# A change to a kernel

A Trainium2 kernel in raw Bass. Each change is traced through the code before it is run; then its result is given, and at the end why.

## The inputs

From the reference program:

~~~python
D_MODEL = 2048
BATCH = 1
SEQ = 256
DEPTH = 2
N_A_LAYERS = DEPTH // 2
N_B_LAYERS = DEPTH - N_A_LAYERS
RWKV_HEAD = 64
RWKV_HEADS = D_MODEL // RWKV_HEAD
D_DECAY_LORA = max(32, int(round(1.8 * D_MODEL ** 0.5 / 32)) * 32)
D_AAA_LORA = max(32, int(round(1.8 * D_MODEL ** 0.5 / 32)) * 32)
D_GATE_LORA = max(32, int(round(0.6 * D_MODEL ** 0.8 / 32)) * 32)
GN_EPS = 64e-5
MOBA_HEAD_DIM = 128
MOBA_HEADS = D_MODEL // MOBA_HEAD_DIM
MOBA_BLOCK = 256
MOBA_TOPK = 3
MOBA_Q_CHUNK = 32
NEG = -1e30
D_FF = ((8 * D_MODEL // 3 + 255) // 256) * 256
ALPHA = (2 * DEPTH) ** 0.25
BETA = (8 * DEPTH) ** -0.25
LN_EPS = 1e-5
kernel_name = "yoco_rwkv7_moba_deepnorm"
_drawn_inputs = setup_inputs
def setup_inputs(seed: int = 0) -> dict:
    key = jax.random.key(seed)
    ks = iter(jax.random.split(key, 40))
    f32 = jnp.float32
    D, F, H, N = D_MODEL, D_FF, RWKV_HEADS, RWKV_HEAD
    A, Bn = N_A_LAYERS, N_B_LAYERS
    HD = MOBA_HEADS * MOBA_HEAD_DIM
    def dense(shape, fan_in, scale=1.0):
        return jax.random.normal(next(ks), shape, f32) * (scale * fan_in ** -0.5)
    def noise(shape, s):
        return jax.random.normal(next(ks), shape, f32) * s
    ratio = jnp.arange(D, dtype=f32) / (D - 1)
    w0_base = -6.0 + 5.0 * ratio ** 0.85 + 0.5
    return {
        "x": jax.random.normal(next(ks), (BATCH, SEQ, D), f32),
        "a_mix": jax.random.uniform(next(ks), (A, 6, D), f32, 0.1, 0.9),
        "a_w_r": dense((A, D, D), D),
        "a_w_k": dense((A, D, D), D),
        "a_w_v": dense((A, D, D), D),
        "a_w_o": dense((A, D, D), D, BETA),
        "a_w0": w0_base[None, :] + noise((A, D), 0.1),
        "a_w1": dense((A, D, D_DECAY_LORA), D, 0.1),
        "a_w2": dense((A, D_DECAY_LORA, D), D_DECAY_LORA, 0.1),
        "a_a0": noise((A, D), 0.1),
        "a_a1": dense((A, D, D_AAA_LORA), D, 0.1),
        "a_a2": dense((A, D_AAA_LORA, D), D_AAA_LORA, 0.1),
        "a_g1": dense((A, D, D_GATE_LORA), D),
        "a_g2": dense((A, D_GATE_LORA, D), D_GATE_LORA),
        "a_k_k": 0.85 + noise((A, D), 0.02),
        "a_k_a": 1.0 + noise((A, D), 0.02),
        "a_r_k": -0.04 + noise((A, H, N), 0.02),
        "a_lnx_w": 1.0 + noise((A, D), 0.02),
        "a_lnx_b": noise((A, D), 0.02),
        "kv_w_k": dense((D, HD), D),
        "kv_w_v": dense((D, HD), D),
        "b_w_q": dense((Bn, D, HD), D),
        "b_w_o": dense((Bn, HD, D), HD, BETA),
        "ffn_w_gate": dense((DEPTH, D, F), D),
        "ffn_w_up": dense((DEPTH, D, F), D),
        "ffn_w_down": dense((DEPTH, F, D), F, BETA),
        "ln1_w": 1.0 + noise((DEPTH, D), 0.02),
        "ln1_b": noise((DEPTH, D), 0.02),
        "ln2_w": 1.0 + noise((DEPTH, D), 0.02),
        "ln2_b": noise((DEPTH, D), 0.02),
    }
def setup_inputs(seed=0):
    import zlib
    import numpy as np
    out = dict(_drawn_inputs(seed))
    spreads = {}
    factors = {'a_w1': 8.0,
     'a_w2': 8.0,
     'a_a0': 5.771,
     'a_a1': 8.0,
     'a_a2': 8.0,
     'a_k_k': 8.0,
     'a_k_a': 8.0,
     'a_r_k': 7.811,
     'a_lnx_w': 8.0,
     'a_lnx_b': 8.0}
    for name, (base, spread) in spreads.items():
        noise = np.random.default_rng([zlib.crc32(name.encode()), seed]).standard_normal(out[name].shape)
        drawn = base * np.exp(spread * noise) if base else spread * noise
        out[name] = __import__('jax').numpy.asarray(drawn.astype(out[name].dtype))
    for name, factor in factors.items():
        out[name] = (out[name] * factor).astype(out[name].dtype)
    return out
~~~

## The kernel

This version passes the check below. Parts that the changes do not touch are left out, as marked.

~~~python
from contextlib import ExitStack
import numpy as np
import concourse.bass as bass
from concourse import mybir
F32 = mybir.dt.float32
F32R = mybir.dt.float32r
ALU = mybir.AluOpType
ACT = mybir.ActivationFunctionType
AX = mybir.AxisListType
P = 128
D = 2048
T = 256
TT = T // P
KT = D // P
NB = 512
NJ = D // NB
FF = 5632
FT = FF // P
# ... lines 19 to 25 stand in the diff
CJ = KT // KC
CF = FT // KC
LR = 96
LG = 256
HD = 64
CHUNK = 64
PAIRS = D // P
GROUPS = PAIRS // 2
EARLY = GROUPS // 2
LATE = GROUPS - EARLY
TURNS = [("value", 4), ("value", 5), ("gate", 0), ("gate", 1), ("value", 6), ("value", 7)] + [("gate", g) for g in range(2, GROUPS)]
UNITS = {"value": KT * TT, "gate": 2 * TT}
SOME = {"sums": 2, "state1": 1, "inner3": 1, "outer3": 1, "outer4": 2, "inner5": 3, "outer5": 4}
FILL = (
    {"inner1": 3, "outer1": 2, "inner2": 2, "state1": 3, "inner3": 2, "outer3": 3, "outer4": 2, "inner5": 3, "outer5": 4},
    SOME,
    {"sums": 2, "state1": 1, "inner3": 1, "outer3": 1, "outer4": 1, "inner5": 4, "outer5": 4},
    SOME,
    SOME,
    {"sums": 2, "state1": 1, "inner3": 1, "outer3": 3, "outer4": 2, "inner5": 3, "outer5": 4},
    {"sums": 4, "state1": 4, "inner3": 2, "outer3": 3, "outer4": 4, "inner5": 3, "outer5": 4},
    {"inner1": 4, "sums": 2, "state1": 2, "inner3": 4, "outer3": 2, "inner4": 2, "outer4": 2, "inner5": 2},
)
WHOLE = 4
ZOUT = [(0, ch) for ch in range(WHOLE, 7)] + [(1, ch) for ch in range(7)] + [(0, 7), (1, 7)]
ZMADE = {4: 1, 5: 2, 6: 3, 0: 4, 1: 5, 2: 6, 3: 7, 7: 8}
STEPS = 8
KEPT = 4
OUT = [(0, ch) for ch in range(5)] + [(1, 0), (0, 5)] + [(1, ch) for ch in range(1, 6)] + [(0, 6), (0, 7), (1, 6), (1, 7)]
LEVELS = 6
RING2 = KT // 2
LORA_BANKS = (4, 2, 6)
XPIECES = (0, 2, 4, 6, 8, 12, 16)
NX = len(XPIECES) - 1
PIECES = (0, 2, 4, 8, 12, 16)
NP = len(PIECES) - 1
HEADS = 16
DEPTH = 2
ALPHA = float((2 * DEPTH) ** 0.25)
LN_EPS = 1e-5
GN_EPS = 64e-5
NEG = -1e30
SCALE = float(P) ** -0.5
DECAY = float(np.exp(-0.5))
C_ID, C_TI, C_IND, C_I64, C_LM, C_AR, C_CAP = np.cumsum(
    [0, P, P, 2, CHUNK, LEVELS * CHUNK, 2 * CHUNK]).tolist()
C_END = C_CAP + 3 * P
def constants():
    i = np.arange(P)
    s, t = i[:, None], i[None, :]
    same = s // CHUNK == t // CHUNK
    c = np.zeros((P, C_END), np.float32)
    c[:, C_ID:C_ID + P] = s == t
    c[:, C_TI:C_TI + P] = np.where(same & (s <= t), -DECAY, 0)
    c[:, C_IND:C_IND + 2] = np.where(s // CHUNK == np.arange(2)[None, :], -DECAY, 0)
    s, t = i[:, None] % CHUNK, np.arange(CHUNK)[None, :]
    c[:, C_I64:C_I64 + CHUNK] = s == t
    for l in range(LEVELS):
        m = 2 ** l
        a, b = (s, t) if l else (t, s)
        c[:, C_LM + l * CHUNK:C_LM + (l + 1) * CHUNK] = (s == t) | ((a // (2 * m) == b // (2 * m)) & (a // m % 2 == 1) & (b // m % 2 == 0))
    c[:, C_AR:C_AR + CHUNK] = s < t
    c[:, C_AR + CHUNK:C_AR + 2 * CHUNK] = s <= t
    s, t = i[:, None], i[None, :]
    cap = np.where(t <= s, 3e38, NEG / SCALE)
    c[:, C_CAP:C_CAP + P] = cap
    c[:, C_CAP + P:C_CAP + 2 * P] = 3e38
    c[:, C_CAP + 2 * P:C_CAP + 3 * P] = cap
    return c
PH = {}
_c = _j = 0
for _name, _jobs, _per in (("proj", 10, CJ), ("wo", NJ, CJ), ("up0", 2 * FB, CJ), ("down0", NJ, CF), ("kvq", 12, CJ),
                           ("ao", NJ, CJ), ("up1", 2 * FB, CJ), ("down1", NJ, CF)):
    assert _c % RING == 0 and _j % 2 == 0
    PH[_name] = (_c, _j)
    _c += _jobs * _per - (WHOLE if _name == "wo" else 0)
    _j += _jobs
CHUNKS = _c
LANDED = {PH[n][0] + RING + e: e for n in ("up0", "kvq", "up1") for e in range(PLAIN)}
class Count:
    def __init__(self, sem):
        self.sem, self.base, self.n = sem, 0, 0
    def up(self, ins):
        ins.then_inc(self.sem, 1)
# ... lines 110 to 119 left out
def trunk(nc, x, rows, rwkv_rows, lora, w, consts, ln_rows, y):
    with ExitStack() as ctx:
# ... lines 122 to 136 left out
        raw = sb("raw", [P, RING, KC, NB])
        with ExitStack() as early:
            rec2 = sb("rec2", [P, 8192], stack=early)
        whi = sb("whi", [P, RING, KC, NB], F32R)
# ... lines 141 to 203 left out
        XT = [tmp(place, 2, 4 * CHUNK) for place in ("rec2", "a2t")]
# ... lines 205 to 218 left out
        rawf = raw[:].rearrange("p s k n -> p s (k n)").rearrange("p s (k n) -> p s k n", k=FK)
        H = carve(common, 0, TT, D)
# ... lines 221 to 225 left out
        land = carve(big, 88 * KB, PLAIN, KC, NB)
# ... lines 227 to 239 left out
        raw_landed = [sem(f"raw_landed{s}") for s in range(RING)]
        hi_done, split_done, chunk_used = sem("hi_done"), sem("split_done"), sem("chunk_used")
# ... lines 242 to 276 left out
        xhat_done, ln_tr, ln_aff, ln_hi, h_done = (sem(n) for n in ("xhat_done", "ln_tr", "ln_aff", "ln_hi", "h_done"))
# ... lines 278 to 283 left out
        def _(sp):
            def chunk(c, s, src):
                if not isinstance(c, int) or c >= RING:
                    sp.wait_ge(split_done, c - (RING - 1))
                sp.dma_start(raw[:, s], src.rearrange("(k p) n -> p k n", p=P)).then_inc(raw_landed[s], 16)
# ... lines 289 to 293 left out
            def stream_first(c0, m, done):
                for ch in range(CJ):
                    rows = m[ch * KC * P:(ch + 1) * KC * P, 0:NB]
                    if c0 + ch in LANDED:
                        s = ch % RING
                        sp.wait_ge(raw_landed[s], (c0 // RING + 1) * 16)
                        sp.wait_ge(chunk_used, done)
                        sp.dma_start(land[:, ch - RING], rows.rearrange("(k p) n -> p k n", p=P)).then_inc(raw_landed[s], 16)
                    else:
                        chunk(c0 + ch, ch % RING, rows)
            def stream_next(c0, m, cs):
                for ch in range(CJ):
                    rows = m[ch * KC * P:(ch + 1) * KC * P, cs]
                    if ch < PLAIN:
                        sp.wait_ge(chunk_used, c0 - CJ + ch + 1)
                        sp.wait_ge(raw_landed[ch], ((c0 + ch) // RING) * 16)
                        sp.dma_start(raw[:, ch], rows.rearrange("(k p) n -> p k n", p=P)).then_inc(raw_landed[ch], 16)
# ... lines 311 to 340 left out
            for n in range(LATE * KT // FK):
                if n == RING:
                    sp.wait_ge(chunk_used, PH["wo"][0])
# ... lines 344 to 347 left out
                if n < RING:
                    sp.wait_ge(split_done, PH["wo"][0] - RING + n + 1)
# ... lines 350 to 354 left out
            for g in range(WHOLE):
                sp.wait_ge(fill_used, LATE * KT // FK - RING + g + 1)
                sp.dma_start(raw[:, g], w["o"][g * KC * P:(g + 1) * KC * P, 0:NB].rearrange("(k p) n -> p k n", p=P)).then_inc(fill_landed[g], 16)
# ... lines 358 to 386 left out
        def _(pool):
# ... lines 388 to 423 left out
            def then(k, ins):
                pstep.up(ins)
# ... lines 426 to 456 left out
            pool.wait_ge(chunk_used, PH["wo"][0])
# ... lines 458 to 480 left out
            pool.wait_ge(chunk_used, PH["wo"][0] + RING)
# ... lines 482 to 495 left out
            load_wb(1, chunk_used, PH["kvq"][0])
# ... lines 497 to 501 left out
            pool.wait_ge(chunk_used, PH["down1"][0])
# ... lines 503 to 508 left out
        def _(pe):
            mm, tr = nc.tensor.matmul, nc.tensor.transpose
            def chunk(c, ch, parity, kt, hi, lo):
                s = (ch + (CF * parity if kt == FT else 0)) % RING
                pe.wait_ge(split_done, c + (ch + 1))
                for k2 in range(KC):
                    k = ch * KC + k2
                    for t in range(TT):
                        o, tok = ps[:, 2 * parity + t, :], slice(t * P, (t + 1) * P)
                        mm(o, hi[:, k, tok], whi[:, s, k2, :], start=(k == 0), stop=False)
                        mm(o, hi[:, k, tok], wlo[:, s, k2, :], start=False, stop=False)
                        last = mm(o, lo[:, k, tok], whi[:, s, k2, :], start=False, stop=(k == kt - 1))
                last.then_inc(chunk_used, 1)
# ... lines 522 to 525 left out
            def last_job(c, u, kt, hi, lo):
                per = kt // KC
                kept = 2 * RING if c + per == CHUNKS else RING
# ... lines 529 to 531 left out
                for t in range(TT):
                    tok = slice(t * P, (t + 1) * P)
                    for ch in range(per - kept, per):
                        s = (ch + (CF if kt == FT else 0)) % RING
                        wh, wl = (held_hi[ch - per + kept], held_lo[ch - per + kept]) if ch < per - RING else (whi[:, s], wlo[:, s])
                        if t == 0:
                            pe.wait_ge(split_done, c + ch + 1)
# ... lines 539 to 543 left out
                        if t == 1:
                            last.then_inc(chunk_used, 1)
# ... lines 546 to 805 left out
            def out_parts(n):
                for _ in range(n):
# ... lines 808 to 811 left out
                    last = mm(ps[:, t, :], zf[:, KC * g + k2, t * P:(t + 1) * P], raw[:, g, k2, :], start=(g == 0 and k2 == 0), stop=False)
# ... lines 813 to 862 left out
                else:
                    z_turned(1, 6)
                inner(s, 5)
                between("inner5")
                if more:
                    products(s + 1, 1)
                else:
                    z_turned(2, 5)
                outer(s, 5)
                between("outer5")
                if more:
                    values(s + 1)
            for n in range(3):
                c, j = n * NJ * CJ, n * NJ
                first_job(c, j // 2, act_ready, n * (KT // KC))
                if n == 2:
                    pe.wait_ge(masks_in, 16)
                    decays(0)
                if n == 0:
                    pe.wait_ge(lora2_copied, 2 * NJ)
                job(c + CJ, j // 2, 1, KT, ahi, alo)
                if n < 2:
                    jobs(c + 2 * CJ, j + 2, NJ - 2, KT, ahi, alo)
            for b in range(2):
                pe.wait_ge(bank_free[b], 6)
            transposes_of(0)
            fill(6)
            for a in range(2):
                products(0, a)
            fill(7)
            values(0)
            fill(7)
            decays(1)
            for s in range(GROUPS):
                slot(s)
            pe.wait_ge(zt_kept, 1)
            z_turned(3, 4)
            pe.wait_ge(zt_kept, 3)
            solutions(GROUPS - 1)
            out_parts(2)
            z_turned(4, 2)
            pe.wait_ge(zt_kept, 4)
            for a in (1, 0):
                chunks_of(GROUPS - 1, a)
            out_parts(2)
            state(GROUPS - 1, 1, lambda: out_parts(1))
            pe.wait_ge(gate_kept, GROUPS)
            z_turned(5, 3)
            out_parts(1)
            state(GROUPS - 1, 2)
            out_parts(2)
            state(GROUPS - 1, 3)
            out_parts(4)
            for q in lq:
                pe.wait_ge(q["y_set"], GROUPS)
            z_turned(6, 6)
            out_parts(4)
            c, j = PH["wo"]
            def z_chunk(e):
                b, ch = ZOUT[e]
                if ch == 0:
                    pe.wait_ge(bank_free[b], j // 2 + 1)
                pe.wait_ge(z_tr_done, ZMADE[ch])
                pe.wait_ge(split_done, c + e + 1)
                for k2 in range(KC):
                    k = ch * KC + k2
                    for t in range(TT):
                        o, tok, s = ps[:, 2 * b + t, :], slice(t * P, (t + 1) * P), e % RING
                        mm(o, ahi[:, k, tok], whi[:, s, k2, :], start=(b == 1 and k == 0), stop=False)
                        mm(o, ahi[:, k, tok], wlo[:, s, k2, :], start=False, stop=False)
                        last = mm(o, alo[:, k, tok], whi[:, s, k2, :], start=False, stop=(k == KT - 1))
                last.then_inc(chunk_used, 1)
            for e in range(len(ZOUT)):
                z_chunk(e)
                if e == 8:
                    z_turned(GROUPS - 1, 5)
            last_two(c + len(ZOUT), j + 2, KT, ahi, alo)
            def normed_job(n, name):
                c, j = PH[name]
# ... lines 942 to 955 stand in the diff
                        last = mm(ps[:, t, :], hF[:, k, tok], raw[:, ch, k2, :], start=(k == 0), stop=False)
                    if t:
                        last.then_inc(chunk_used, 1)
                for b in range(NJ):
                    turned(0, b)
                pe.wait_ge(bank_free[0], j // 2 + 1)
                for ch in range(PLAIN):
                    plain(0, ch)
                for b in range(NJ):
                    turned(1, b)
                for ch in range(PLAIN):
                    plain(1, ch)
                for ch in range(PLAIN, CJ):
                    pe.wait_ge(ln_hi, n * CJ + ch - PLAIN + 1)
                    chunk(c, ch, 0, KT, ahi, alo)
                pe.wait_ge(ln_hi, (n + 1) * CJ)
                job(c + CJ, j // 2, 1, KT, ahi, alo)
            def ffn(layer):
                c0, j0 = PH[f"up{layer}"]
                u0 = layer * FB
                def h_transposes(i):
                    pe.wait_ge(bank_free[1], i + (j0 // 2 + 2 - u0))
                    for f in range(4):
                        for t in range(TT):
                            last = tr(ps[:, 4 + f // 2, (f % 2) * T + t * P:(f % 2) * T + (t + 1) * P], gtmp[:, t, f * P:(f + 1) * P], ident[:])
                    last.then_inc(h_tr, 1)
                normed_job(2 * layer, f"up{layer}")
                with pe.Fori(0, FB - 1) as i:
                    job(i * (2 * CJ) + (c0 + 2 * CJ), i + (j0 // 2 + 1), 0, KT, ahi, alo)
                    h_transposes(i + u0)
                    job(i * (2 * CJ) + (c0 + 3 * CJ), i + (j0 // 2 + 1), 1, KT, ahi, alo)
                    pe.wait_ge(hlo_done, i + (u0 + 1))
                c, j = PH[f"down{layer}"]
                pe.wait_ge(hlo_done, u0 + FB - 1)
                pe.wait_ge(bank_free[0], j // 2 + 1)
                for ch in range(CF):
                    if ch == CF - KC:
                        pe.wait_ge(hlo_done, u0 + FB)
                    chunk(c, ch, 0, FT, hThi, hTlo)
                    if ch == 1:
                        h_transposes(u0 + FB - 1)
                job(c + CF, j // 2, 1, FT, hThi, hTlo)
                last_two(c + 2 * CF, j + 2, FT, hThi, hTlo)
            ffn(0)
            normed_job(1, "kvq")
            jobs(PH["kvq"][0] + 2 * CJ, PH["kvq"][1] + 2, 6, KT, ahi, alo)
            c, j = PH["kvq"][0] + 2 * NJ * CJ, PH["kvq"][1] + 2 * NJ
            job(c, j // 2, 0, KT, ahi, alo)
            def heads_tr(i):
                pe.wait_ge(bank_free[i // 2 % 2], (j + i // 2) // 2 + 2)
                if i >= 2:
                    pe.wait_ge(pt_set, i - 1)
                for h in range(2):
                    hs = slice((2 * i + h) * P, (2 * i + h + 1) * P)
                    for n in range(4):
                        last = tr(ps[:, 4 + h, n * P:(n + 1) * P], (Qn, Kn)[n // 2][:, n % 2, hs], ident[:])
                last.then_inc(qk_tr, 1)
            def scores(i):
                pe.wait_ge(qkt_set, i + 1)
                if i >= 2:
                    pe.wait_ge(o_kept if i - 2 < KEPT else olo_set, i - 1)
                qkt = QKT[i % 2]
                for h in range(2):
                    mm(ps[:, 6 + h, 0:P], qkt[:, h, 0:P], qkt[:, h, 2 * P:3 * P], start=True, stop=True)
                    last = mm(ps[:, 6 + h, P:3 * P], qkt[:, h, P:2 * P], qkt[:, h, 2 * P:4 * P], start=True, stop=True)
                last.then_inc(s_made, 1)
            def probs_tr(i):
                pe.wait_ge(p_normed, i + 1)
                if i + 1 < STEPS:
                    pe.wait_ge(qkt_set, i + 2)
                for h in range(2):
                    for n in range(3):
                        last = tr(ps[:, 4 + h, n * P:(n + 1) * P], Sm[i % 2][:, h, n * P:(n + 1) * P], ident[:])
                last.then_inc(pt_made, 1)
            def heads_out(i):
                pe.wait_ge(pt_set, i + 1)
                if i + 1 < STEPS:
                    pe.wait_ge(s_read, i + 2)
                else:
# ... lines 1035 to 1041 left out
            def out_chunk(e):
# ... lines 1043 to 1046 left out
                pe.wait_ge(split_done, PH["ao"][0] + e + 1)
                for k2 in range(KC):
                    k = ch * KC + k2
                    for t in range(TT):
                        o, tok, s = ps[:, 2 * b + t, :], slice(t * P, (t + 1) * P), e % RING
                        mm(o, ahi[:, k, tok], whi[:, s, k2, :], start=(k == 0), stop=False)
                        mm(o, ahi[:, k, tok], wlo[:, s, k2, :], start=False, stop=False)
                        last = mm(o, alo[:, k, tok], whi[:, s, k2, :], start=False, stop=(k == KT - 1))
                last.then_inc(chunk_used, 1)
# ... lines 1056 to 1091 left out
        def _(act):
            A = nc.scalar.activation
            def split_hi(c, u, n):
                for ch in range(n):
                    s = (c + ch if isinstance(c, int) else ch) % RING
                    act.wait_ge(raw_landed[s], ((c + ch) // RING + 1 if isinstance(c, int) else u + ch // RING + 1) * 16)
                    src = raw[:, s]
                    if isinstance(c, int) and c + ch in LANDED:
                        src = land[:, LANDED[c + ch]]
                        act.wait_ge(chunk_used, c + ch - LANDED[c + ch] - RING)
                    elif not isinstance(c, int) or c + ch >= RING:
                        act.wait_ge(chunk_used, c + (ch - RING + 1))
                    nc.scalar.copy(whi[:, s], src).then_inc(hi_done, 1)
# ... lines 1105 to 1135 left out
            def project(c0, n, dst, col=0):
                with act.Fori(0, n // 2) as i:
                    for b in range(2):
                        split_hi(i * (2 * CJ) + (c0 + b * CJ + RING), i * (2 * CJ // RING) + (c0 + b * CJ + RING) // RING, CJ)
                        act.wait_ge(chunk_used, i * (2 * CJ) + (c0 + (b + 1) * CJ))
# ... lines 1141 to 1152 left out
            def evacuate(c0, b, dst):
                act.wait_ge(chunk_used, c0 + (b + 1) * CJ)
# ... lines 1155 to 1255 left out
                    outer(s, 1, lambda: (keep_gate(3), solutions(s - 1, 0)))
                else:
                    outer(s, 1, (lambda: solutions(s - 1, 0)) if s else None)
                if s and more:
                    own_decays(s + 1)
                outer(s, 2)
                if s == 7:
                    keep_gate(4)
                    keep_gate(5)
                if s in (0, 5):
                    keep({0: 4, 5: 6}[s])
                outer(s, 3)
                if s:
                    outputs(s - 1)
                if s == 7:
                    keep_gate(6)
                if more:
                    turned(s + 1, 0)
                outer(s, 4)
                if s == 7:
                    for g, bank in ((0, 4), (1, 6), (2, 5)):
                        keep_zt(g, bank)
                if s == 2:
                    keep(5)
                if more:
                    turned(s + 1, 1)
                if s == 6:
                    keep(7)
                if s == 2:
                    keep_gate(0)
                outer(s, 5)
                if more:
                    first(s + 1)
                if s in (2, 6):
                    keep_gate({2: 1, 6: 2}[s])
                if more:
                    for a in (1, 0):
                        value_part(s + 1, a)
                if s:
                    squares(s - 1)
                if s + 2 < GROUPS:
                    decays(s + 2)
            keep_zt(3, 4)
            for a in (1, 0):
                solutions(GROUPS - 1, a)
            keep_gate(GROUPS - 1)
            outputs(GROUPS - 1)
            c = PH["wo"][0]
            def z_hi(g, src):
                k = slice(g * KC, (g + 1) * KC)
                if g >= WHOLE:
                    act.wait_ge(z_tr, g + 1)
                nc.scalar.copy(ahi[:, k], src).then_inc(zhi_done, 1)
            def z_bank(bank):
                return ps[:, bank, :].rearrange("p (k t) -> p k t", k=KC)
            z_hi(4, z_bank(2))
            z_hi(5, z_bank(3))
            split_hi(c, 0, 1)
            split_hi(c + 1, 0, 1)
            squares(GROUPS - 1)
            z_hi(6, z_bank(6))
            split_hi(c + 2, 0, 1)
            for g in range(WHOLE):
                z_hi(g, zf[:, KC * g:KC * (g + 1)])
            split_hi(c + 3, 0, 10)
            z_hi(7, z_bank(5))
            split_hi(c + 13, 0, len(ZOUT) + (NJ - 2) * CJ - 13)
            def quiet_jobs(c0, n, kt):
                per = kt // KC
                with act.Fori(0, n // 2 - 1) as i:
                    split_hi(i * (2 * per) + (c0 + RING), i * (2 * per // RING) + (c0 + RING) // RING, 2 * per)
                c = c0 + (n - 2) * per + RING
                split_hi(c, c // RING, 2 * per - RING)
            def norm_affine(n, c0):
                def affine(t):
                    for b in range(NJ):
                        act.wait_ge(ln_tr, (n * TT + t) * NJ + b + 1)
                        for k2 in range(4):
                            k = 4 * b + k2
# ... lines 1335 to 1343 stand in the diff
                nc.scalar.copy(whi[:, PLAIN], raw[:, PLAIN]).then_inc(hi_done, 1)
                affine(1)
            def held_out():
                act.wait_ge(bank_free[0], (PH["down1"][1] + NJ - 2) // 2 + 2)
                for ch in range(CHUNKS - 2 * RING, CHUNKS):
                    s, late = ch % RING, ch >= CHUNKS - RING
                    act.wait_ge(raw_landed[s], (ch // RING + 1) * 16)
                    if late:
                        act.wait_ge(chunk_used, ch - 2 * RING + 1)
                    nc.scalar.copy(whi[:, s] if late else held_hi[ch - CHUNKS + 2 * RING], raw[:, s]).then_inc(hi_done, 1)
            def ffn(layer):
                c0, _ = PH[f"up{layer}"]
                u0 = layer * FB
                def hidden_hi(i, f0):
                    act.wait_ge(h_tr, i + 1)
                    A(hThi[:, f0, :], ps[:, 4:6, :].rearrange("p a (k t) -> p (a k) t", k=2), ACT.Copy).then_inc(hhi_done, 1)
                split_hi(c0 + RING, c0 // RING + 1, CJ)
                act.wait_ge(chunk_used, c0 + CJ)
                A(gtmp, ps[:, 0:2, :], ACT.Silu).then_inc(bank_free[0], 1)
                split_hi(c0 + RING + CJ, c0 // RING + 1 + CJ // RING, CJ)
                act.wait_ge(h_done, (1 if layer == 0 else 3) * TT)
                with act.Fori(0, FB - 1) as i:
                    c = i * (2 * CJ) + (c0 + 2 * CJ)
                    u = i * (2 * CJ // RING) + (c0 + 2 * CJ) // RING
                    split_hi(c + RING, u + 1, CJ)
                    act.wait_ge(h_tr, i + (u0 + 1))
                    act.wait_ge(chunk_used, c + CJ)
                    A(gtmp, ps[:, 0:2, :], ACT.Silu).then_inc(bank_free[0], 1)
                    hidden_hi(i + u0, bass.ds(i * 4, 4))
                    split_hi(c + (RING + CJ), u + (1 + CJ // RING), CJ)
                c = PH[f"down{layer}"][0] + RING
                split_hi(c, c // RING, 1)
                hidden_hi(u0 + FB - 1, slice((FB - 1) * 4, FB * 4))
                split_hi(c + 1, c // RING, NJ * CF - RING - 1 - layer * 2 * RING)
            norm_affine(0, PH["up0"][0])
            ffn(0)
            norm_affine(1, PH["kvq"][0])
            c = PH["kvq"][0]
            split_hi(c + RING, c // RING + 1, CJ + 6)
            act.wait_ge(h_done, 2 * TT)
            for b in range(2):
                if b == 1:
                    split_hi(c + RING + CJ + 6, 0, 2)
                act.wait_ge(chunk_used, c + (b + 1) * CJ)
                nc.scalar.copy(Kn[:, :, b * NB:(b + 1) * NB], ps[:, 2 * b:2 * b + 2, :]).then_inc(bank_free[b], 1)
            project(c + 2 * CJ, 2, Kn, 2 * NB)
            project(c + NJ * CJ, NJ, Vn)
            q0 = c + 2 * NJ * CJ
            def keep_q(b):
                act.wait_ge(chunk_used, q0 + (b + 1) * CJ)
                nc.scalar.copy(Qn[:, :, b * NB:(b + 1) * NB], ps[:, 2 * (b % 2):2 * (b % 2) + 2, :]).then_inc(bank_free[b % 2], 1)
            def probs(i):
                sm, mx = Sm[i % 2], asm[i % 2]
                act.wait_ge(nm_set, i + 1)
                for h in range(2):
                    A(sm[:, h, 0:P], sm[:, h, 0:P], ACT.Exp, bias=mx[:, 0, 0, h:h + 1], scale=SCALE, accum_out=mx[:, 1, 0, h:h + 1])
                    last = A(sm[:, h, P:3 * P], sm[:, h, P:3 * P], ACT.Exp, bias=mx[:, 0, 1, h:h + 1], scale=SCALE, accum_out=mx[:, 1, 1, h:h + 1])
                last.then_inc(p_set, 1)
            def keep_pt(i):
                act.wait_ge(pt_made, i + 1)
                nc.scalar.copy(PT[i % 2], ps[:, 4:6, 0:3 * P]).then_inc(pt_set, 1)
            def keep_out(i):
                act.wait_ge(o_made, i + 1)
                if i < KEPT:
                    nc.scalar.copy(okept[:, i], ps[:, 6:8, 0:T]).then_inc(o_kept, 1)
                    return
                act.wait_ge(chunk_used, min(PH["ao"][0], PH["ao"][0] - CJ + i + 1))
                nc.scalar.copy(ahi[:, 2 * i:2 * i + 2], ps[:, 6:8, 0:T]).then_inc(ohi_set, 1)
            def hand_over(i):
                act.wait_ge(chunk_used, PH["ao"][0] - CJ + i + 1)
                nc.scalar.copy(ahi[:, 2 * i:2 * i + 2], okept[:, i]).then_inc(ohi_set, 1)
            A(nsmall[:, 0:1], rstd[:, 0:1], ACT.Exp)
            split_hi(q0 + RING, 0, CJ)
            keep_q(0)
            for p in range(STEPS):
                ahead = q0 + CJ + 4 * p + RING
                split_hi(ahead, 0, 1)
                if p == 5:
                    hand_over(0)
# ... lines 1423 to 1448 left out
        def _(dve):
            V = nc.vector
            step = Count(dve_step)
            def then(ins):
                step.up(ins)
# ... lines 1454 to 1466 left out
            def split_lo(c, n, s0=0):
                for ch in range(n):
                    s = (s0 + ch) % RING
                    dve.wait_ge(hi_done, c + (ch + 1))
                    src = land[:, LANDED[c + ch]] if isinstance(c, int) and c + ch in LANDED else raw[:, s]
                    V.tensor_tensor(wlo[:, s], src, whi[:, s].bitcast(F32), ALU.subtract).then_inc(split_done, 1)
# ... lines 1473 to 1491 left out
            split_lo(0, RING - 1)
            def mix(n, m, g):
                if n:
                    dve.wait_ge(chunk_used, n * NJ * CJ - CJ + g + 1)
                if n < 2 and (g >= 2 or n):
                    dve.wait_ge(act_ready, n * (KT // KC) + g - 1)
                for k2 in range(KC):
                    k = g * KC + k2
                    ins = mixed(xxT[:, k] if n == 2 else mtmp[:, g % 2, k2], m, k)
                ins.then_inc(mix_done, 1)
# ... lines 1502 to 1545 left out
            def quiet(c0, n, kt=KT):
                per = kt // KC
                with dve.Fori(0, n // 2) as i:
                    split_lo(i * (2 * per) + (c0 + RING), 2 * per)
            def splits(c0, b, asides, n=4):
                for part in range(n):
                    split_lo(c0 + b * CJ + RING + 2 * part, 2, 2 * part % RING)
# ... lines 1553 to 1556 left out
            def splits_and_mix(n, m):
                for g in range(CJ):
                    split_lo(n * NJ * CJ - CJ + RING + g, 1, g % RING)
# ... lines 1560 to 1568 left out
            split_lo(RING - 1, 1, RING - 1)
# ... lines 1570 to 1594 left out
            def first_block(g, a):
                q = lq[a]
                dve.wait_ge(q["g_set"], g + 1)
                ins = V.tensor_tensor(XT[g % 2][:, a].rearrange("p (h t c) -> p h t c", h=2, t=TT),
                                      G[g % 2][:, a, 0, :, 0].rearrange("p t h c -> p h t c"),
                                      mask_lv[:, 0].unsqueeze(1).unsqueeze(1).broadcast_to([P, 2, TT, CHUNK]), ALU.mult)
                if a:
                    ins.then_inc(first_set, 1)
# ... lines 1603 to 1652 left out
            dve.wait_ge(chunk_used, PH["wo"][0])
# ... lines 1654 to 1702 left out
                group_norm(GROUPS - 2, part)
            state(GROUPS - 1, 2)
            c = PH["wo"][0]
            def z_lo(g, src):
                k = slice(g * KC, (g + 1) * KC)
                dve.wait_ge(zhi_done, ZMADE[g])
                V.tensor_tensor(alo[:, k], src, ahi[:, k].bitcast(F32), ALU.subtract).then_inc(z_tr_done, 1)
            def z_bank(bank):
                return ps[:, bank, :].rearrange("p (k t) -> p k t", k=KC)
            def finish(g):
                yv, vv, gv = (m[:, :, g * 2 * P:(g + 1) * 2 * P] for m in (R_, KN_, L_))
                dve.wait_ge(parw_in[g % 2], 16 * (g // 2 + 1))
                dve.wait_ge(gate_kept, g + 1)
                then(V.tensor_tensor(yv, yv, bcast_row(parw[:, g % 2]), ALU.mult))
                then(V.tensor_tensor(yv, yv, vv, ALU.add))
                V.tensor_tensor(yv, yv, gv, ALU.mult).then_inc(last_z, 1)
            dve.wait_ge(bonus_set, GROUPS)
            z_lo(4, z_bank(2))
            z_lo(5, z_bank(3))
            split_lo(c, 1)
            group_norm(GROUPS - 1, 0)
            group_norm(GROUPS - 1, 1)
            split_lo(c + 1, 1, 1)
            z_lo(6, z_bank(6))
            split_lo(c + 2, 1, 2)
            for g in range(WHOLE):
                z_lo(g, zf[:, KC * g:KC * (g + 1)])
            for n in range(2, 6):
                split_lo(c + n + 1, 1, (n + 1) % RING)
                group_norm(GROUPS - 1, n)
            dve.wait_ge(y_normed, GROUPS)
            split_lo(c + 7, 1, 7 % RING)
            finish(GROUPS - 1)
            split_lo(c + 8, 5)
            z_lo(7, z_bank(5))
            def residual(c0, kt, n):
                per = kt // KC
                done = [c0 + (b + 1) * per for b in range(NJ)]
                if n in (0, 2):
                    order = (ZOUT, OUT)[n // 2]
                    done = [c0 + 1 + max(e for e, (b, _) in enumerate(order) if b == 0)] + [c0 + len(order) + m * per for m in range(3)]
                at = c0 + RING + {0: 9, 1: 1, 2: 2 * CJ - RING, 3: 1}[n]
                ends = [n + RING for n in done[:3]] + done[3:]
                if n in (0, 2):
                    ends[0] -= 1
                for b in range(NJ):
                    for ch in range(at, ends[b]):
                        s = ch % RING
                        e = ch - CHUNKS + 2 * RING
                        wh, wl = (held_hi[e], held_lo[e]) if 0 <= e < RING else (whi[:, s], wlo[:, s])
                        dve.wait_ge(hi_done, ch + 1)
                        V.tensor_tensor(wl, raw[:, s], wh.bitcast(F32), ALU.subtract).then_inc(split_done, 1)
                    at = ends[b]
                    if b == NJ - 1:
                        break
                    dve.wait_ge(chunk_used, done[b])
                    if b == 0 and n == 0:
                        dve.wait_ge(h0_in, 16)
                    cs = slice(b * NB, (b + 1) * NB)
                    V.scalar_tensor_tensor(out=Zn[:, :, cs], in0=H[:, :, cs], scalar=ALPHA, in1=ps[:, 2 * (b % 2):2 * (b % 2) + 2, :],
                                           op0=ALU.mult, op1=ALU.add).then_inc(bank_free[b % 2], 1)
                    dve.wait_ge(bank_free[b % 2], (c_jobs[n] + b) // 2 + 2)
                    for t in range(TT):
                        V.bn_stats(stats[:, t, b, :], Zn[:, t, cs])
            def last_block(c0, kt, n, t):
                c_next = c0 + NJ * kt // KC - (WHOLE if n == 0 else 0)
                cs = slice((NJ - 1) * NB, NJ * NB)
                if t == 0:
                    dve.wait_ge(tile_done, n + 1)
                else:
                    dve.wait_ge(chunk_used, c_next)
                ins = V.scalar_tensor_tensor(out=Zn[:, t, cs], in0=H[:, t, cs], scalar=ALPHA, in1=ps[:, 2 + t, :], op0=ALU.mult, op1=ALU.add)
                if t == 0 and c_next == CHUNKS:
                    then(ins)
                elif t == 0:
                    ins.then_inc(split_done, 1)
                    dve.wait_ge(split_done, c_next + 1)
                else:
# ... lines 1781 to 1789 stand in the diff
                V.tensor_scalar(var[:, t:t + 1], mv[:, t, 1:2], LN_EPS, None, ALU.add).then_inc(var_set, 1)
            def centred(n, t, b):
                if b == 0:
                    dve.wait_ge(root_set, n * TT + t + 1)
# ... lines 1794 to 1800 stand in the diff
            def norm(n, c_prev, kt, c0):
                for t in range(TT):
                    last_block(c_prev, kt, n, t)
                    for b in range(NJ):
                        centred(n, t, b)
                for g in range(PLAIN, CJ):
                    split_act(n, g)
                    split_lo(c0 + g, 1, g % RING)
                dve.wait_ge(chunk_used, c0 + PLAIN)
                for g in range(PLAIN):
                    split_act(n, g)
            c_jobs = [PH["wo"][1], PH["down0"][1], PH["ao"][1], PH["down1"][1]]
            def natural(n, t, j):
                if j == 0:
                    dve.wait_ge(wb_in, (n + 1) * 16)
                    then(V.tensor_tensor(H[:, t], Zn[:, t], wb[:, 0], ALU.mult))
                else:
                    V.tensor_tensor(H[:, t], H[:, t], wb[:, 1], ALU.add).then_inc(h_done, 1)
            def natural_and_split(n, c0):
                c = c0 + CJ
                for t in range(TT):
                    for j in range(2):
                        split_lo(c, 2, c % RING)
                        natural(n, t, j)
                        c += 2
                split_lo(c, c0 + RING + 2 * CJ - c, c % RING)
            def ffn(layer):
                c0, j0 = PH[f"up{layer}"]
                u0 = layer * FB
                def multiply(c_end, up_seen):
                    dve.wait_ge(bank_free[0], up_seen)
                    dve.wait_ge(chunk_used, c_end)
                    V.tensor_tensor(gtmp, gtmp, ps[:, 2:4, :], ALU.mult).then_inc(bank_free[1], 1)
                def hidden_lo(i, f0):
                    dve.wait_ge(hhi_done, i + 1)
                    V.tensor_tensor(hTlo[:, f0, :], ps[:, 4:6, :].rearrange("p a (k t) -> p (a k) t", k=2),
                                    hThi[:, f0, :].bitcast(F32), ALU.subtract).then_inc(hlo_done, 1)
                natural_and_split(2 * layer, c0)
                with dve.Fori(0, FB - 1) as i:
                    c = i * (2 * CJ) + (c0 + 2 * CJ)
                    multiply(c, i + (j0 // 2 + 2))
                    split_lo(c + RING, CJ)
                    hidden_lo(i + u0, bass.ds(i * 4, 4))
                    split_lo(c + (RING + CJ), CJ)
                multiply(c0 + FB * 2 * CJ, j0 // 2 + FB + 1)
                split_lo(PH[f"down{layer}"][0] + RING, 1)
                hidden_lo(u0 + FB - 1, slice((FB - 1) * 4, FB * 4))
            residual(PH["wo"][0], KT, 0)
            norm(0, PH["wo"][0], KT, PH["up0"][0])
            ffn(0)
            residual(PH["down0"][0], FT, 1)
            norm(1, PH["down0"][0], FT, PH["kvq"][0])
            natural_and_split(1, PH["kvq"][0])
            quiet(PH["kvq"][0] + 2 * CJ, 6)
            q0 = PH["kvq"][0] + 2 * NJ * CJ
            def ahead(at):
                split_lo(q0 + at + RING, 1, at % RING)
            def keep_qkt(i):
                dve.wait_ge(qk_tr, i + 1)
                if i >= 2:
                    dve.wait_ge(s_made, i - 1)
                V.tensor_copy(QKT[i % 2], ps[:, 4:6, :]).then_inc(qkt_set, 1)
            def maxima(i):
                sm, mx = Sm[i % 2], asm[i % 2][:, 0]
                dve.wait_ge(s_made, i + 1)
                if i >= 2:
                    dve.wait_ge(pt_made, i - 1)
                V.tensor_tensor(sm, ps[:, 6:8, 0:3 * P], cap.unsqueeze(1).broadcast_to([P, 2, 3 * P]), ALU.min).then_inc(s_read, 1)
                dve.wait_ge(s_read, i + 1)
                V.tensor_reduce(mx[:, 0], sm[:, :, 0:P], AX.X, ALU.max)
                then(V.tensor_reduce(mx[:, 1], sm[:, :, P:3 * P], AX.X, ALU.max))
                V.tensor_scalar(mx, mx, NEG / SCALE, -SCALE, ALU.max, ALU.mult).then_inc(nm_set, 1)
            def norm_probs(i):
                sm, rs = Sm[i % 2], asm[i % 2][:, 2]
                dve.wait_ge(p_set, i + 1)
                then(V.reciprocal(rs, asm[i % 2][:, 1]))
                V.tensor_tensor(sm[:, :, 0:P], sm[:, :, 0:P], rs[:, 0].unsqueeze(2).broadcast_to([P, 2, P]), ALU.mult)
                V.tensor_tensor(sm[:, :, P:3 * P], sm[:, :, P:3 * P], rs[:, 1].unsqueeze(2).broadcast_to([P, 2, 2 * P]),
                                ALU.mult).then_inc(p_normed, 1)
            def out_lo(i):
                dve.wait_ge(ohi_set, i + 1)
                V.tensor_tensor(alo[:, 2 * i:2 * i + 2], okept[:, i] if i < KEPT else ps[:, 6:8, 0:T],
                                ahi[:, 2 * i:2 * i + 2].bitcast(F32), ALU.subtract).then_inc(olo_set, 1)
            split_lo(q0 + RING, CJ)
            dve.wait_ge(cap_in, 16)
            for p in range(STEPS):
                at = CJ + 4 * p
                keep_qkt(p)
# ... lines 1889 to 1949 left out
~~~

## The check

Each version is built for the chip and then run in the instruction-level simulator with its race detector on. The run must end, and the outputs must be finite and agree with the reference within bounds. A version can fail by a data race, a semaphore race, a deadlock, NaN or inf, wrong values, a read of memory that it has not written, or a refusal by the build. The simulator fills memory that was never written with NaN and refuses most reads of bytes that still belong to an earlier tile.

## Change 1, to the kernel above

~~~diff
--- before.py
+++ after.py
@@ -19,7 +19,7 @@
 FB = FF // NB
 KC = 2
 RING = 4
-PLAIN = 3
+PLAIN = 2
 SOLID = 2
 FK = 4
 FU = FK * 2
@@ -942,14 +942,14 @@
                 def turned(t, b):
                     pe.wait_ge(xhat_done, (n * TT + t) * NJ + b + 1)
                     if t:
-                        pe.wait_ge(ln_aff, n * TT * NJ + b + 1)
+                        pe.wait_ge(ln_aff, n * TT * CJ + 2 * (b + 1))
                     for k2 in range(4):
                         k = 4 * b + k2
                         last = tr(ps[:, 4 + b, k2 * P:(k2 + 1) * P], Zn[:, t, k * P:(k + 1) * P], ident[:])
                     last.then_inc(ln_tr, 1)
                 def plain(t, ch):
                     tok = slice(t * P, (t + 1) * P)
-                    pe.wait_ge(ln_aff, (n * TT + t) * NJ + ch // 2 + 1)
+                    pe.wait_ge(ln_aff, (n * TT + t) * CJ + ch + 1)
                     pe.wait_ge(raw_landed[ch], (c // RING + 1) * 16)
                     for k2 in range(KC):
                         k = ch * KC + k2
@@ -1335,9 +1335,10 @@
                             ins = A(hF[:, k, t * P:(t + 1) * P], ps[:, 4 + b, k2 * P:(k2 + 1) * P], ACT.Identity,
                                     scale=lnT[:, (n * 2) * KT + k:(n * 2) * KT + k + 1],
                                     bias=lnT[:, (n * 2 + 1) * KT + k:(n * 2 + 1) * KT + k + 1])
-                            if t == 0 and k < PLAIN:
+                            if t == 0 and k % KC == 0 and k < PLAIN * KC:
                                 ins.then_inc(hi_done, 1)
-                        ins.then_inc(ln_aff, 1)
+                            if k % KC == KC - 1:
+                                ins.then_inc(ln_aff, 1)
                 affine(0)
                 act.wait_ge(raw_landed[PLAIN], (c0 // RING + 1) * 16)
                 act.wait_ge(chunk_used, c0 + PLAIN - RING + 1)
@@ -1781,9 +1782,9 @@
                     ins.then_inc(bank_free[1], 1)
                     dve.wait_ge(bank_free[1], (c_jobs[n] + NJ - 1) // 2 + 2)
                 ins = V.bn_stats(stats[:, t, NJ - 1, :], Zn[:, t, cs])
-                if c_next < CHUNKS:
+                if c_next < CHUNKS and t:
                     ins.then_inc(split_done, 1)
-                    dve.wait_ge(split_done, c_next + 2 + t)
+                    dve.wait_ge(split_done, c_next + PLAIN)
                 else:
                     then(ins)
                 then(V.bn_aggr(mv[:, t, :], stats[:, t]))
@@ -1794,7 +1795,7 @@
                 cs = slice(b * NB, (b + 1) * NB)
                 V.tensor_scalar(Zn[:, t, cs], Zn[:, t, cs], mv[:, t, 0:1], rstd[:, t:t + 1], ALU.subtract, ALU.mult).then_inc(xhat_done, 1)
             def split_act(n, g):
-                dve.wait_ge(ln_aff, (n * TT + 1) * NJ + g // 2 + 1)
+                dve.wait_ge(ln_aff, (n * TT + 1) * CJ + g + 1)
                 k = slice(g * KC, (g + 1) * KC)
                 then(V.tensor_copy(ahi[:, k], hF[:, k]))
                 V.tensor_tensor(alo[:, k], hF[:, k], ahi[:, k].bitcast(F32), ALU.subtract).then_inc(ln_hi, 1)
~~~

### Trace

1. The diff, in order.
   - `PLAIN` 3 to 2: alters `LANDED`, the depth of `land`, the `ch < PLAIN` branch of `stream_next`, and the plain and split ranges.
   - PE `turned` and `plain`: new `ln_aff` thresholds.
   - ACT `affine`: `hi_done` on even k below 4, `ln_aff` on every odd k.
   - DVE `last_block`: the t=0 `bn_stats` no longer increments `split_done`; the t=1 wait becomes `c_next + PLAIN`.
   - DVE `split_act`: new `ln_aff` threshold.

2. Constants: KT=16, KC=2, CJ=8, RING=4, TT=2, NJ=4. `LANDED` now holds c0+4 to slot 0 and c0+5 to slot 1 of `land`, for c0 of up0, kvq and up1. The carve shrinks, so space is no question.

3. Does `ln_aff` still count right? `affine(t)` visits four banks with two odd k each, 8 increments per t and 16 per n. Turning bank b for t=1 overwrites what `affine(0)` read; 2(b+1) increments past n*16 mean bank b was read. For b=0 that is 2, after k=1 and k=3; for b=3 it is 8. `plain(t, ch)` asks (2n+t)*8+ch+1, and chunk ch uses k=2ch and 2ch+1: the increment at k=2ch+1 is number ch+1. `split_act` asks (2n+1)*8+g+1, the same count for t=1. All three agree.

4. Does `split_done` still count the plain chunks? At t=0 the `scalar_tensor_tensor` increments to c_next+1, and DVE waits for that. The t=0 `bn_stats` now takes `then(ins)`, so `bn_aggr` keeps an ordering through `dve_step` (the body of `then` is printed as `step.up(ins)`; `Count` is partly left out). At t=1 `bn_stats` increments to c_next+2 and the wait is c_next+2. That gives two for two plain chunks. For c_next equal to `CHUNKS`, `else` applies at both t, as before.

5. Does `hi_done` count the ring's first four chunks? Take n=0 and c0 = PH["up0"][0]. `ZOUT` has 3+7+2 = 12 entries, and `split_hi(c + 13, 0, len(ZOUT) + (NJ - 2) * CJ - 13)` ends just below wo+28, which is c0. So `hi_done` stands at c0. `affine(0)` adds one at k=0 and one at k=2: c0+2. `nc.scalar.copy(whi[:, PLAIN], raw[:, PLAIN])` is one copy, now of slot 2: c0+3. The next ACT splits are in `ffn(0)`: `split_hi(c0 + RING, ...)`, beginning at c0+4. Before the change the copy was of slot 3 and closed the group. Now nothing printed copies `raw[:, 3]` to `whi[:, 3]` for chunk c0+3.

6. Who consumes chunk c0+3? DVE `norm` runs `for g in range(PLAIN, CJ)`: g=2 waits `hi_done` c0+3, met by the copy of slot 2. For g=3, `split_lo(c0 + 3, 1, 3)` waits `hi_done >= c0+4` and then computes `raw[:, 3]` minus `whi[:, 3]` into `wlo[:, 3]`. The increment to c0+4 is ACT's copy of chunk c0+4 from `land[:, 0]` into `whi[:, 0]`. So `whi[:, 3]` still holds chunk c0-1.

7. Is the DVE read of `raw[:, 3]` ordered after its DMA? The DMA signals `raw_landed[3]`. The route used to be ACT's `act.wait_ge(raw_landed[PLAIN], ...)`, then `hi_done`. That wait is now on `raw_landed[2]`. ACT's wait for c0+4 is on `raw_landed[0]`. PE's `plain` waits on `raw_landed[0]` and `raw_landed[1]`. In `stream_first`, SP waits on `raw_landed[s]` only for s of 0 and 1 before the `land` loads.

8. Could the later `land` load on the same SP queue prove that chunk c0+3 landed? The Trainium skill, on DMA queues, rings and completion order, says completion is not FIFO per issuing engine; one DMA's full semaphore says nothing about another's. The ordering a kernel has is that DMA's own completion semaphore. ACT's first wait on `raw_landed[3]` for this round comes with chunk c0+7, whose load waits for `split_done` c0+4 in `chunk`, thus after the DVE read. The read of `raw[:, 3]` has no order against its DMA write: a data race.

9. Does the stale `whi[:, 3]` race too? PE `chunk` 3 waits `split_done` c0+4 and reads slot 3; ACT rewrites it for c0+7 after `chunk_used >= c0+4`. That slot is ordered, only stale. hi plus lo still roughly restores raw, but the `alo` term uses the wrong weights.

10. What becomes of the missing increment? DVE for chunk x now needs ACT's chunk x+1.
   - First trip: g=7 needs ACT c0+8, which needs `chunk_used` c0+5; PE chunk 4 has its split. It moves.
   - Middle: the up loop's `split_lo` of c0+27 needs ACT c0+28, after `h_tr` and `hidden_hi`. `multiply` already ran, and PE has splits through c0+26, so it moves.
   - Start of down0, base U: `split_lo(U+4)` needs ACT U+5, after `hidden_hi` of the last block. PE reaches `h_transposes` at ch 1 with the splits it has, so it moves.
   - End: down0 has 88 chunks. ACT's printed call stops at U+87, leaving `hi_done` at U+87. In `residual(..., 1)` DVE at chunk U+87 waits for U+88. The next ACT increment is in `norm_affine(1, ...)`, behind `ln_tr`, hence PE `turned`, hence `xhat_done` from DVE's `norm(1, ...)`, which follows the blocked residual. That is a certain hang, far later.

11. SP with the smaller `PLAIN`: chunk c0+6 now enters `raw[:, 2]` after `split_done >= c0+3`, and DVE's `split_lo` of c0+2 supplies that. `stream_next` loads slots 0 and 1 after `chunk_used` of the plain chunks. Its branch for the other slots is left out.

12. Weighing. The counts of `ln_aff` and `split_done` hold. The one-slot copy does not cover slots 2 and 3. Two faults follow: the unordered read of `raw[:, 3]` in the first norm, and the `hi_done` cycle at the end of down0. The race is met first and hangs on no particular timing for a detector that follows semaphores. Stale values would surface only in the output. The forecast is a data race, with a deadlock the nearest alternative if the detector credits queue order or the hang ends the run unreported.

Verdict before the run: it fails with a data race (chance of passing: 2 in 100).

### Result

The version deadlocked.

~~~text
DeadlockException: Deadlock detected!
simulate(): machine quiescent with 65 timeline(s) still parked — deadlock:
  core 0 I-13475: parked on SemWait { wait: SyncWait { sync_type: semaphore, id: 225, ant_name: Some("ln_tr"), wait_mode: sem_ge_imm, wait_value: Some(9), wait_reg: None }, receive_overhead_ns: 8 }
  core 0 I-16276: parked on SemWait { wait: SyncWait { sync_type: semaphore, id: 104, ant_name: Some("hi_done"), wait_mode: sem_ge_imm, wait_value: Some(372), wait_reg: None }, receive_overhead_ns: 7 }
[cut]
~~~

## Trying a fix

Steps 5 and 10 found it. The message, which is cut, shows `hi_done` 372, down0's U+88 with U = 284, and `ln_tr` 9, the first transposes of `norm_affine(1, ...)`. With `PLAIN` at 2, that function must copy every slot from `PLAIN` to `RING - 1`.

~~~diff
--- before.py
+++ after.py
@@ -1341,7 +1341,8 @@
                                 ins.then_inc(ln_aff, 1)
                 affine(0)
-                act.wait_ge(raw_landed[PLAIN], (c0 // RING + 1) * 16)
-                act.wait_ge(chunk_used, c0 + PLAIN - RING + 1)
-                nc.scalar.copy(whi[:, PLAIN], raw[:, PLAIN]).then_inc(hi_done, 1)
+                for s in range(PLAIN, RING):
+                    act.wait_ge(raw_landed[s], (c0 // RING + 1) * 16)
+                    act.wait_ge(chunk_used, c0 + s - RING + 1)
+                    nc.scalar.copy(whi[:, s], raw[:, s]).then_inc(hi_done, 1)
                 affine(1)
             def held_out():
~~~

Two increments from `affine(0)` and two copies bring `hi_done` to c0+4, so every later split waits for its own chunk. Slot 3 gets its own landing wait, which also closes the race of steps 7 and 8. The waits for `chunk_used` c0-1 and c0 are met before PE starts `normed_job`. No space is added. The remaining risk is a left-out line that still uses the old `ln_aff` counts or assumes three plain chunks; a pass is likely. Chance of passing: 88 in 100.

The patched version passed the check.

The pass confirms that one more copy and increment close the count. It does not show by itself that the landing wait removes a race, since no run printed one; the patched version was not run on a chip. The patch cures the fault and keeps the whole change. It adds only waits for the new read and write. The words "that function must copy every slot" are too strong: other code, or another engine that can write SBUF, could copy slot 3, given the same order and count.

## Why change 1 failed

The rule is the code's: chunk ch's low half waits for ch+1 increments of `hi_done`, so each chunk needs one increment of its own. A chunk that is split raises it with its copy into `whi` (in `held_out`, for four chunks, into `held_hi`); for a plain chunk `affine(0)` raises it without a copy. Before the change `PLAIN` was `RING - 1`, so one copy of slot `PLAIN` was the whole rest of the ring, and its landing wait covered the slot that VectorE read next. A chip would run the same counts and hang too (not run).

The trace in hindsight. Steps 5 and 10 found the cause and both ends of the cycle; step 12 ranked it wrongly. It took "The forecast is a data race" from step 8, assuming that the detector would object to VectorE's `raw[:, 3]` read. The run got past the first norm and no race is printed, though part of the output is cut. Why the detector was silent is not shown; that it credits order on the SP queue is only a possibility. Step 8 also overstates the DMA page of the Trainium skill in "one DMA's full semaphore says nothing about another's". The page's example is a later DMA that uses one engine, and it says that a semaphore increment lands only after every earlier write from its own SDMA engine. So whether the `land` load's full count covers chunk c0+3 turns on whether that load uses every engine that chunk c0+3 used. Data writes by themselves are not ordered, and no run here settles whether the read is a hazard on a chip. The hang needed no such assumption: the increments up to the end of down0 were countable from the printed code.

Step 12 also says that the copy "does not cover slots 2 and 3"; it covers 2 and misses only 3, as step 5 has it. The patched version has neither fault: it waits on `raw_landed[3]` before it reads slot 3, and it refreshes `whi[:, 3]`.

To carry over. When a constant that splits a ring between two treatments changes, check each single-slot statement that stood for "the rest of the ring", here `RING - PLAIN` copies, and carry its semaphore's total to the last wait. A count one short can be hidden by the next chunk's increment until the producer stops for another phase.
